# A change to a kernel

A Trainium2 kernel in raw Bass. Each change is traced through the code before it is run; then its result is given, and at the end why.

## The inputs

From the reference program:

~~~python
D_MODEL = 1024
BATCH = 1
SEQ = 1024
DEPTH = 1
CHUNK = 64
GDN_HEADS = 4
GDN_DK = 128
GDN_DV = 128
GDN_QK = GDN_HEADS * GDN_DK
GDN_VW = GDN_HEADS * GDN_DV
CONV_K = 4
FX_HEADS = 8
FX_DH = 64
FX_W = FX_HEADS * FX_DH
Q_BLOCK = 128
PEER_HEADS = 8
PEER_NKEYS = 128
PEER_DKEY = 256
PEER_TOPK = 16
PEER_NEXPERTS = PEER_NKEYS * PEER_NKEYS
PEER_TOKEN_BLOCK = 128
DEEPNORM_ALPHA = (2.0 * DEPTH) ** 0.25
DEEPNORM_BETA = (8.0 * DEPTH) ** -0.25
IN_SIZES = (GDN_QK, GDN_QK, GDN_VW, GDN_VW, GDN_HEADS, GDN_HEADS, FX_W, FX_W, FX_W, FX_HEADS, D_MODEL, D_MODEL)
IN_WIDTH = sum(IN_SIZES)
IN_VALUE_SEGMENTS = (2, 8)
kernel_name = 'hybrid_gdn_fox_peer_deepnorm'
_drawn_inputs = setup_inputs
def setup_inputs(seed: int = 0) -> dict:
    key = jax.random.key(seed)
    ks = jax.random.split(key, 20)
    f32 = jnp.float32
    L = DEPTH
    beta = DEEPNORM_BETA
    col_scale = np.ones((IN_WIDTH,), np.float32)
    off = np.cumsum((0,) + IN_SIZES)
    for seg in IN_VALUE_SEGMENTS:
        col_scale[off[seg]:off[seg + 1]] = beta
    nrm = jax.random.normal
    x = nrm(ks[0], (BATCH, SEQ, D_MODEL), f32)
    w_in = nrm(ks[1], (L, D_MODEL, IN_WIDTH), f32) * (D_MODEL ** -0.5) * jnp.asarray(col_scale)
    gdn_conv_w = nrm(ks[2], (L, CONV_K, 2 * GDN_QK + GDN_VW), f32) * (CONV_K ** -0.5)
    gdn_a_log = jnp.log(jax.random.uniform(ks[3], (L, GDN_HEADS), f32, 1.0, 16.0))
    dt = jnp.exp(jax.random.uniform(ks[4], (L, GDN_HEADS), f32, math.log(1e-3), math.log(1e-1)))
    gdn_dt_bias = dt + jnp.log(-jnp.expm1(-dt))
    gdn_norm_w = 1.0 + 0.02 * nrm(ks[5], (L, GDN_DV), f32)
    fox_f_bias = 2.0 + 0.1 * nrm(ks[6], (L, FX_HEADS), f32)
    w_out_gdn = nrm(ks[7], (L, GDN_VW, D_MODEL), f32) * (GDN_VW ** -0.5) * beta
    w_out_fox = nrm(ks[8], (L, FX_W, D_MODEL), f32) * (FX_W ** -0.5) * beta
    w_o = nrm(ks[9], (L, D_MODEL, D_MODEL), f32) * (D_MODEL ** -0.5) * beta
    ln1_g = 1.0 + 0.02 * nrm(ks[10], (L, D_MODEL), f32)
    ln1_b = 0.02 * nrm(ks[11], (L, D_MODEL), f32)
    peer_wq = nrm(ks[12], (L, D_MODEL, PEER_HEADS * PEER_DKEY), f32) * (D_MODEL ** -0.5)
    peer_keys = nrm(ks[13], (L, PEER_HEADS, 2, PEER_NKEYS, PEER_DKEY // 2), f32) * ((PEER_DKEY // 2) ** -0.5)
    peer_u = nrm(ks[14], (L, PEER_NEXPERTS, D_MODEL), f32) * (D_MODEL ** -0.5)
    peer_v = nrm(ks[15], (L, PEER_NEXPERTS, D_MODEL), f32) * beta
    ln2_g = 1.0 + 0.02 * nrm(ks[16], (L, D_MODEL), f32)
    ln2_b = 0.02 * nrm(ks[17], (L, D_MODEL), f32)
    return {'x': x, 'w_in': w_in, 'gdn_conv_w': gdn_conv_w, 'gdn_a_log': gdn_a_log, 'gdn_dt_bias': gdn_dt_bias, 'gdn_norm_w': gdn_norm_w, 'fox_f_bias': fox_f_bias, 'w_out_gdn': w_out_gdn, 'w_out_fox': w_out_fox, 'w_o': w_o, 'ln1_g': ln1_g, 'ln1_b': ln1_b, 'peer_wq': peer_wq, 'peer_keys': peer_keys, 'peer_u': peer_u, 'peer_v': peer_v, 'ln2_g': ln2_g, 'ln2_b': ln2_b}
def setup_inputs(seed=0):
    import zlib
    import numpy as np
    out = dict(_drawn_inputs(seed))
    spreads = {}
    factors = {'gdn_norm_w': 4.391, 'fox_f_bias': 35.928, 'ln2_g': 8.16, 'ln2_b': 8.214}
    for name, (base, spread) in spreads.items():
        noise = np.random.default_rng([zlib.crc32(name.encode()), seed]).standard_normal(out[name].shape)
        drawn = base * np.exp(spread * noise) if base else spread * noise
        out[name] = __import__('jax').numpy.asarray(drawn.astype(out[name].dtype))
    for name, factor in factors.items():
        out[name] = (out[name] * factor).astype(out[name].dtype)
    return out
~~~

## The kernel

This version passes the check below. Parts that the changes do not touch are left out, as marked.

~~~python
import concourse.bass as bass
from concourse import mybir
from contextlib import ExitStack
F32 = mybir.dt.float32
U32 = mybir.dt.uint32
ALU = mybir.AluOpType
ACT = mybir.ActivationFunctionType
AX = mybir.AxisListType
D = 1024
SEQ = 1024
P = 128
KB = D // P
T = 512
HALVES = SEQ // T
TT = T // P
GH = 4
FH = 8
FD = 64
PH = 8
TOPK = 16
ALPHA = 2.0 ** 0.25
NEG = -3.0e38
ROWS = 96
BETA0, FOX0 = 32, 64
LEVELS = 6
UNIT = 2
UNITS = TOPK // UNIT
GROUPS = TT * PH
ARENA = 19000
I_QKV, I_Z, I_SM, I_FQK, I_FV, I_MIX, I_WO, I_PQ = 0, 12, 13, 14, 22, 23, 31, 33
ITEMS = 49
def build(nc, x, xT, w_qkv, w_z, w_sm, w_fqk, w_fv, w_mix, w_out, w_pq, conv_w, bias96, alog96,
          norm_w, ln, experts, out):
    ctx = ExitStack()
    with ctx:
        def sb(name, shape, dt=F32):
            return ctx.enter_context(nc.sbuf_tensor(name, shape, dt))
        def sem(name):
            return ctx.enter_context(nc.semaphore(name))
        def sems(name, n=2):
            return [sem(f"{name}{i}") for i in range(n)]
        def dram(name, *shape):
            return nc.dram_tensor(name, list(shape), F32, kind="Internal").ap()
        B = [ctx.enter_context(nc.psum_tensor(f"bank{i}", [P, 512], F32)) for i in range(8)]
        BY = B[6:8]
# ... lines 46 to 81 left out
            def __init__(self, at):
                self.at = at
            def take(self, *shape, rows=P):
                n = 1
                for s in shape:
                    n *= s
                v = arena[0:rows, self.at:self.at + n]
                self.at += n
                assert self.at <= ARENA, self.at
                if len(shape) == 2:
                    v = v.rearrange("p (a b) -> p a b", a=shape[0])
                if len(shape) == 3:
                    v = v.rearrange("p (a b c) -> p a b c", a=shape[0], b=shape[1])
                return v
# ... lines 96 to 117 left out
        MS = r.take(2, GH, P)
# ... lines 119 to 135 left out
        mixT = r.take(KB, T)
# ... lines 137 to 146 left out
        h1T = r.take(KB, T)
        st, mv = r.take(2, 6), r.take(2)
        r = Region(after_h1)
        qp = r.take(2, T)
# ... lines 151 to 160 left out
        s_w = sems("s_w")
        s_wdone = sem("s_wdone")
# ... lines 163 to 179 left out
        s_pq, s_pqe, s_scr, s_sce, s_top = sems("s_pq"), sems("s_pqe"), sems("s_scr"), sems("s_sce"), sems("s_top")
# ... lines 181 to 186 left out
        block = ctx.enter_context(nc.Block())
        def item(n, w):
            return wslot[:, n % 2, 0:w * 128].rearrange("p (k c) -> p k c", k=w)
        def wide(n):
            return wslot[:, n % 2, :].rearrange("p (k c) -> p k c", k=KB)
        def flat(v):
            return v.rearrange("p a b -> p (a b)")
        def slots(hf, u):
            if hf == 0 or u < 4:
                return [ringA[:, UNIT * (u % 4) + k, :] for k in range(UNIT)]
            return [ringB[:, UNIT * (u - 4) + k, :] for k in range(UNIT)]
        def uses(hf, b, u):
            if hf == 0:
                return u % 4, 2 * b + u // 4
            return (u, b + 2 * GROUPS) if u < 4 else (u, b)
        def two_before(hf, b, u):
            r, used = uses(hf, b, (u - 2) % UNITS)
            return (r, used) if u >= 2 else (r, used - (2 if hf == 0 else 1))
        @block.sync
        def _(sp):
# ... lines 207 to 211 left out
            def load(n, dst, src, i=0):
                if n >= 2:
                    sp.wait_ge(s_wdone, n - 1 + 2 * i)
                sp.dma_start(dst, src).then_inc(s_w[n % 2], 16)
            def load_pairs(first, w, src, at, count):
                with sp.Fori(0, count // 2) as i:
                    for j in range(2):
                        n = first + at + j
                        load(n, item(n, w), src[bass.ds(2 * i + (at + j), 1)].rearrange("a p k c -> p (a k) c"), i)
            for hf in range(HALVES):
                n0 = ITEMS * hf
                half = slice(hf * T, (hf + 1) * T)
                if hf:
                    sp.wait_ge(s_sel, PH * hf)
                    sp.wait_ge(s_h1st, 16 * hf)
                sp.dma_start(xTs, xT[:, half].rearrange("(k p) t -> p k t", p=P)).then_inc(s_xT, 16)
# ... lines 228 to 259 left out
                W = T * (hf + 1)
# ... lines 261 to 275 left out
                for j in range(2):
                    load(n0 + I_WO + j, wide(n0 + I_WO + j), w_out[j])
                sp.wait_ge(s_wdone, n0 + I_WO)
                for j in range(2):
                    sp.wait_ge(s_mix[j], 1 + 4 * (hf + 1))
# ... lines 281 to 290 left out
        def _(pool):
# ... lines 292 to 331 left out
            for hf in range(HALVES):
                def stage(b):
                    pool.tensor_copy(istage[:, :], eidx[:, hf, :, :, :].rearrange("p t h k -> p (t h) k")
                                     [:, bass.ds(b, 1), :].rearrange("p a k -> p (a k)")).then_inc(s_stage, 1)
                def gates(b):
                    pool.tensor_copy(gcur[:, :], gate[:, hf, :, :, :].rearrange("p t h k -> p (t h) k")
                                     [:, bass.ds(b, 1), :].rearrange("p a k -> p (a k)")).then_inc(s_stage, 1)
# ... lines 339 to 351 left out
                def weigh(b, u):
                    k = slice(UNIT * u, UNIT * (u + 1))
                    pool.wait_ge(s_gel, UNITS * b + (UNITS * GROUPS * hf + u + 1))
                    pool.tensor_tensor(wgt[:, k], gel[:, k], gcur[:, k], ALU.mult).then_inc(s_wgt, 1)
                ahead = 4 if hf == 0 else UNITS
                pool.wait_ge(s_sel, PH * (hf + 1))
                if hf:
                    pool.wait_ge(s_h1st, 16 * (hf + 1))
                    pool.wait_ge(s_wdone, ITEMS * HALVES)
                pool.wait_ge(s_idx, 2 * UNITS * GROUPS * hf) if hf else None
                stage(0)
                pool.wait_ge(s_stage, 2 * GROUPS * hf + 1)
# ... lines 364 to 388 left out
        def _(act):
# ... lines 390 to 394 left out
            act.activation(alog_c[:, :], alog_c[:, :], ACT.Exp).then_inc(s_cst2, 1)
            def gelu(hf, b, u):
                k = slice(UNIT * u, UNIT * (u + 1))
                act.wait_ge(s_dot, UNITS * b + (UNITS * GROUPS * hf + u + 1))
                act.activation(gel[:, k], dots[:, k], ACT.Gelu).then_inc(s_gel, 1)
            def diags(hf, b, u):
                act.wait_ge(s_wgt, UNITS * b + (UNITS * GROUPS * hf + u + 2))
                r, used = two_before(hf, b, u)
                act.wait_ge(s_pv[r], used + 2)
                for c in range(UNIT * u, UNIT * (u + 1)):
                    last = act.activation(diag[:, c % (2 * UNIT), :], ident[:, :], ACT.Copy, scale=wgt[:, c:c + 1])
                last.then_inc(s_diag, 1)
            def peer(hf, b, u0, u1, d0=None, d1=None):
                d0, d1 = (u0, u1) if d0 is None else (d0, d1)
                for u in range(min(u0, d0), UNITS + 2):
                    if u0 <= u < u1:
                        gelu(hf, b, u)
                    if d0 <= u - 1 < d1:
                        diags(hf, b, u - 1)
            def load_h(tile):
                act.dma_start(h_cur[:, :], d_h1[bass.ds(tile * P, P), :]).then_inc(s_hc, 16)
            def tile_end(tile, more=True):
                act.wait_ge(s_yv, tile + 1)
                act.activation(pmv[:, 1:2], pmv[:, 1:2], ACT.Sqrt).then_inc(s_ys, 1)
                if more:
                    load_h(tile + 1)
                act.wait_ge(s_y, tile + 1)
                act.dma_start(out[bass.ds(tile * P, P), :], Y[:, :]).then_inc(s_out, 16)
            for hf in range(HALVES):
# ... lines 424 to 429 left out
                with act.Fori(0, 3) as i:
                    for j in range(4):
                        r, c = j % 2, 2 * i + (j // 2 + 6 * hf)
                        act.wait_ge(s_wdone, 4 * i + (n0 + j + 1))
                        act.wait_ge(s_conv[r], 1 + c)
                        act.activation(raw[:, r, 3:T + 3], B[r][:, :], ACT.Copy).then_inc(s_raw[r], 1)
                        if on and j:
                            diags(0, i, 2 * j - 1)
# ... lines 438 to 463 left out
                act.activation(rowsT[:, :, :], B[5][:, 0:TT * ROWS].rearrange("p (a b) -> p a b", a=TT),
                               ACT.Copy).then_inc(s_rTe, 1)
                if on:
                    peer(0, 3, 4, 8)
                with act.Fori(0, 2) as i:
                    for j in range(4):
                        r = j % 2
                        act.wait_ge(s_wdone, 4 * i + (n0 + I_FQK + j + 1))
                        act.wait_ge(s_fst[r], 32 * i + (16 + 160 * hf + 96 + 16 * (j // 2)))
                        act.activation(fst[:, r, :], B[r][:, :], ACT.Copy,
                                       scale=(FD ** -0.5 if r == 0 else 1.0)).then_inc(s_fev[r], 1)
                        act.wait_ge(s_fev[r], 2 * i + (2 + j // 2 + 4 * hf))
                        act.dma_start(d_fqk[bass.ds(4 * i + j, 1), :, half].rearrange("a p t -> p (a t)"),
# ... lines 477 to 479 left out
                for tt in range(TT):
                    act.wait_ge(s_nat, 16 * hf + 4 + tt + 1)
                    act.activation(fvs[:, tt, :], B[2 + tt % 2][:, :], ACT.Copy).then_inc(s_natev[tt % 2], 1)
                    if on:
                        peer(0, 6, 2 * tt, 2 * tt + 2)
# ... lines 485 to 490 left out
                with act.Fori(0, TT) as c:
# ... lines 492 to 500 left out
                    act.activation(egc, colS[:, 0:GH], ACT.Exp)
                    act.activation(vt, qkvt[:, 8:12, :], ACT.Copy).then_inc(g["exps"], 1)
                    if on:
                        gelu(0, 8 + 2 * c, 0)
# ... lines 505 to 510 left out
                    act.wait_ge(g["t0p"], tau)
                    act.activation(flat(Tm), B[1][:, :], ACT.Copy).then_inc(g["t0"], 1)
                    for l in range(LEVELS):
                        act.wait_ge(g["lp"], c * LEVELS + (TT * hf * LEVELS + l + 2))
                        act.activation(flat(Pm), B[4][:, :], ACT.Copy).then_inc(g["lpe"], 1)
                        if on:
                            gelu(0, 8 + 2 * c, l + 1)
                            diags(0, 8 + 2 * c, l)
                    if on:
                        gelu(0, 8 + 2 * c, 7)
                        diags(0, 8 + 2 * c, 6)
                        diags(0, 8 + 2 * c, 7)
                    act.wait_ge(g["wu"], tau)
                    act.activation(flat(wT), B[1][:, :], ACT.Copy).then_inc(g["wte"], 1)
                    if on:
                        peer(0, 9 + 2 * c, 0, 2)
                    act.wait_ge(g["o"], tau)
                    act.activation(flat(o), B[4][:, :], ACT.Copy)
                    act.drain()
                    act.activation(osq, o, ACT.Square).then_inc(g["osq"], 1)
# ... lines 531 to 535 left out
                    act.activation(oTg[:, :, bass.ds(c * P, P)],
                                   B[0][:, :].rearrange("p (a b) -> p a b", a=GH), ACT.Copy).then_inc(g["oT"], 1)
                    if on:
                        peer(0, 9 + 2 * c, 5, 8)
                if on:
                    tile_end(1)
                with act.Fori(0, FH // 2) as i:
                    it = i + 4 * hf
                    def softmax(m):
                        nk = 4 * hf + m % 4 + 1
                        act.wait_ge(s_sc[m % 2], 4 * it + (m // 2 + 2))
                        act.activation(sx[:, m % 2, 0:nk * P], sx[:, m % 2, 0:nk * P], ACT.Exp,
                                       bias=nm[:, m % 2:m % 2 + 1],
                                       accum_out=rsum[:, m % 2:m % 2 + 1]).then_inc(s_ex[m % 2], 1)
                    softmax(0)
                    for m in range(8):
                        if m < 7:
                            softmax(m + 1)
                        if on and m:
                            gelu(0, 16 + i, m - 1)
                            if m >= 2:
                                diags(0, 16 + i, m - 2)
                        nk = 4 * hf + m % 4 + 1
                        act.wait_ge(s_T, 8 * it + (m + 2))
                        act.wait_ge(s_O, 8 * it + (m + 1))
                        for k0 in range(0, nk, 4):
                            k1 = min(nk, k0 + 4)
                            last = act.activation(flat(pT[:, k0:k1, :]), B[4 + k0 // 4][:, 0:(k1 - k0) * P], ACT.Copy)
                        last.then_inc(s_Te, 1)
                    if on:
                        gelu(0, 16 + i, 7)
                        diags(0, 16 + i, 6)
                        diags(0, 16 + i, 7)
                for tt in range(TT):
                    act.wait_ge(s_OT, 4 * hf + tt + 1)
                    act.activation(oTf[:, :, tt * P:(tt + 1) * P],
                                   B[4 + tt % 2][:, :].rearrange("p (a b) -> p a b", a=4), ACT.Copy).then_inc(s_OTe, 1)
                with act.Fori(0, 4) as i:
                    for j in range(2):
                        it = i + (4 * hf + 1)
                        act.wait_ge(s_ga[j], it)
                        act.wait_ge(s_mix[j], it)
                        act.activation(sg[:, j, 0, :], B[3 * j][:, :], ACT.Sigmoid).then_inc(s_sga[j], 1)
                        act.wait_ge(s_gb2[j], it)
                        act.activation(sg[:, j, 1, :], B[3 * j + 2][:, :], ACT.Sigmoid).then_inc(s_sg[j], 1)
                        if on:
                            peer(0, 20 + i, *((0, 2), (2, 8))[j])
                if on:
                    tile_end(2)
                for tt in range(TT):
                    act.wait_ge(s_var, 4 * hf + tt + 1)
                    act.activation(mv[:, 1:2], mv[:, 1:2], ACT.Sqrt).then_inc(s_std, 1)
                for tt in range(TT):
                    act.wait_ge(s_hT, 4 * hf + tt + 1)
                    for k in range(2):
                        last = act.activation(h1T[:, 4 * k:4 * k + 4, tt * P:(tt + 1) * P],
                                              B[2 * (tt % 2) + k][:, :].rearrange("p (a b) -> p a b", a=4), ACT.Copy)
                    last.then_inc(s_hTe, 1)
                with act.Fori(0, PH) as i:
                    it = i + (PH * hf + 1)
                    for j in range(2):
                        act.wait_ge(s_pq[j], it)
                        act.activation(qp[:, j, :], B[j][:, :], ACT.Copy).then_inc(s_pqe[j], 1)
                    for j in range(2):
                        act.wait_ge(s_scr[j], it)
                        act.wait_ge(s_top[j], it)
                        act.activation(sc[:, j, :, :], B[2 + j][:, :].rearrange("p (a b) -> p a b", a=TT),
                                       ACT.Copy).then_inc(s_sce[j], 1)
                        if on:
                            peer(0, 24 + i, 2 * j, 2 * j + 2)
                    act.wait_ge(s_gx, it)
                    act.activation(bv, bv, ACT.Exp).then_inc(s_gxe, 1)
                    if on:
                        peer(0, 24 + i, 4, 8)
                if on:
                    tile_end(3, more=False)
            act.wait_ge(s_h1st, 32)
            for u in (2, 3):
                act.wait_ge(s_pv[u], 2 * GROUPS + 1)
            with act.Fori(0, TT) as t:
                load_h(t + TT)
                with act.Fori(0, PH) as h:
                    peer(1, t * PH + h, 0, UNITS)
                tile_end(t + TT, more=False)
        @block.vector
        def _(dve):
# ... lines 622 to 629 left out
            def top16(vals, v16, i16):
                dve.max(v16[:, 0:8], vals)
                dve.drain()
                dve.max_index(i16[:, 0:8].bitcast(U32), v16[:, 0:8], vals)
                dve.drain()
                dve.match_replace(vals, v16[:, 0:8], vals, NEG)
                dve.drain()
                dve.max(v16[:, 8:16], vals)
                dve.drain()
                dve.max_index(i16[:, 8:16].bitcast(U32), v16[:, 8:16], vals)
            def layernorm(v, gb, stats, mean_var, s_v, s_s, s_val):
                for k in range(2):
                    dve.bn_stats(stats[:, k, :], v[:, k * 512:(k + 1) * 512])
                dve.drain()
                dve.bn_aggr(mean_var[:, 0:2], flat(stats[:, :, :]))
                dve.drain()
                dve.tensor_scalar(mean_var[:, 1:2], mean_var[:, 1:2], 1e-5, None, ALU.add).then_inc(s_v, 1)
                dve.wait_ge(s_s, s_val)
                dve.reciprocal(mean_var[:, 1:2], mean_var[:, 1:2])
                dve.drain()
                dve.tensor_scalar(v, v, mean_var[:, 0:1], mean_var[:, 1:2], ALU.subtract, ALU.mult)
                dve.drain()
                dve.tensor_tensor(v, v, gb[:, 0, :], ALU.mult)
                dve.drain()
                return dve.tensor_tensor(v, v, gb[:, 1, :], ALU.add)
            def peer(hf, b, u0, u1):
                for u in range(u0, u1):
                    r, used = uses(hf, b, u)
                    dve.wait_ge(s_gat[r], 16 * UNIT * used + 16 * UNIT)
                    for n, slot in enumerate(slots(hf, u)):
                        c = UNIT * u + n
                        last = dve.tensor_tensor_reduce(
                            out=slot[:, 0:D], in0=slot[:, 0:D], in1=h_cur[:, :], scale=1.0, scalar=0.0,
                            op0=ALU.mult, op1=ALU.add, accum_out=dots[:, c:c + 1])
                    last.then_inc(s_dot, 1)
            def tile_start(tile):
                dve.wait_ge(s_hc, 16 * tile + 16)
                dve.memset(pmv[:, 0:1], 0.0)
            def tile_end(tile):
                dve.wait_ge(s_tile, tile + 1)
                for k in range(2):
                    dve.bn_stats(pst[:, k, :], BY[k][:, :])
                dve.drain()
                dve.bn_aggr(pmv[:, 0:2], flat(pst[:, :, :]))
                dve.drain()
                dve.tensor_scalar(pmv[:, 1:2], pmv[:, 1:2], 1e-5, None, ALU.add).then_inc(s_yv, 1)
                dve.wait_ge(s_ys, tile + 1)
                dve.reciprocal(pmv[:, 1:2], pmv[:, 1:2])
                dve.drain()
                dve.wait_ge(s_out, 16 * tile + 16)
                for k in range(2):
                    last = dve.tensor_scalar(Y[:, k * 512:(k + 1) * 512], BY[k][:, :], pmv[:, 0:1], pmv[:, 1:2],
                                             ALU.subtract, ALU.mult)
                last.then_inc(s_yadd, 1)
                dve.drain()
                dve.tensor_tensor(Y[:, :], Y[:, :], ln2B[:, 0, :], ALU.mult)
                dve.drain()
                dve.tensor_tensor(Y[:, :], Y[:, :], ln2B[:, 1, :], ALU.add).then_inc(s_y, 1)
            for hf in range(HALVES):
# ... lines 689 to 712 left out
                if on:
                    peer(0, 3, 0, 4)
                dve.wait_ge(s_wdone, n0 + I_SM + 1)
                V, A, E, U, L, XS = sm
                dve.tensor_scalar(V, B[4][0:ROWS, :], bias_c[:, :], None, ALU.add)
# ... lines 718 to 854 left out
                with dve.Fori(0, FH // 2) as i:
                    it = i + 4 * hf
                    def scores(m):
                        j, qt, r = m // 4, m % 4, m % 2
                        nk = 4 * hf + qt + 1
                        if qt == 0:
                            dve.wait_ge(s_att[j], 64 * it + 64)
                            dve.tensor_tensor(cBd, cB[:, j, hf * T:(hf + 1) * T].rearrange("p (a b) -> p a b", a=TT),
                                              negup[:, None, :].to_broadcast([P, TT, P]), ALU.add)
                            dve.drain()
                        dve.wait_ge(s_S[r], 4 * it + (m // 2 + 1))
                        dve.wait_ge(s_T, 8 * it + max(m, 1))
                        n_full = (nk - 1) * P
                        for k0 in range(0, n_full, 512):
                            k1 = min(n_full, k0 + 512)
                            dve.tensor_tensor(sx[:, r, k0:k1], B[2 * r + k0 // 512][:, 0:k1 - k0], cB[:, j, k0:k1],
                                              ALU.subtract)
                        off = n_full % 512
                        dve.tensor_tensor(sx[:, r, n_full:n_full + P], B[2 * r + n_full // 512][:, off:off + P],
                                          cBd[:, qt, :], ALU.subtract)
                        dve.drain()
                        dve.tensor_reduce(nm[:, r:r + 1], sx[:, r, 0:nk * P], AX.X, ALU.max, negate=True).then_inc(s_sc[r], 1)
                    scores(0)
                    for m in range(8):
                        if m < 7:
                            scores(m + 1)
                        j, qt, r = m // 4, m % 4, m % 2
                        dve.wait_ge(s_O, 8 * it + (m + 2))
                        dve.reciprocal(rinv[:, r:r + 1], rsum[:, r:r + 1])
                        dve.drain()
                        dve.tensor_scalar(Osb[:, qt, bass.ds(i * P + FD * j, FD)], B[4][:, 0:FD], rinv[:, r:r + 1],
                                          None, ALU.mult).then_inc(s_Oe, 1)
                        if qt == 3:
                            dve.drain().then_inc(s_attd[j], 1)
                        if on:
                            peer(0, 16 + i, m, m + 1)
                with dve.Fori(0, 4) as i:
                    for j in range(2):
                        dve.drain()
                        dve.wait_ge(s_sg[j], i + (4 * hf + 1))
                        dve.wait_ge(s_wdone, 2 * i + (n0 + I_MIX + j + 1))
                        for k in range(2):
                            dve.tensor_tensor(mt[:, k, :], sg[:, j, k, :], B[3 * j + 1 - k][:, :], ALU.mult)
                        dve.drain()
                        dve.tensor_tensor(flat(mixT[:, bass.ds(2 * i + j, 1), :]), mt[:, 0, :], mt[:, 1, :],
                                          ALU.add).then_inc(s_mix[j], 1)
                        if on:
                            peer(0, 20 + i, 4 * j, 4 * j + 4)
                if on:
                    tile_end(2)
                    tile_start(3)
                dve.wait_ge(s_xn, 48 * (hf + 1))
                for nh in range(2):
                    for tt in range(TT):
                        dve.wait_ge(s_nat, 16 * hf + 8 + 4 * nh + tt + 1)
                        dve.scalar_tensor_tensor(h1[:, tt, nh * 512:(nh + 1) * 512], xn[:, tt, nh * 512:(nh + 1) * 512],
                                                 ALPHA, B[2 + tt % 2][:, :], ALU.mult, ALU.add).then_inc(s_natev[tt % 2], 1)
                dve.drain()
                for tt in range(TT):
                    layernorm(h1[:, tt, :], ln1B, st, mv, s_var, s_std, 4 * hf + tt + 1).then_inc(s_h1, 1)
                    dve.drain()
                with dve.Fori(0, PH) as i:
                    for j in range(2):
                        dve.wait_ge(s_sce[j], i + (PH * hf + 2))
                        dve.memset(tv[:, j, :, :], NEG)
                        dve.drain()
                        for tt in range(TT):
                            top16(sc[:, j, tt, :], tv[:, j, tt, :], ti[:, j, tt, :])
                        dve.drain()
                        dve.tensor_copy(tf[:, j, :, :], ti[:, j, :, :].bitcast(U32)).then_inc(s_top[j], 1)
                        if on:
                            peer(0, 24 + i, 2 * j, 2 * j + 2)
                    dve.drain()
                    for tt in range(TT):
                        dve.tensor_tensor(cand[:, tt, :].rearrange("p (a b) -> p a b", a=TOPK),
                                          tv[:, 0, tt, :, None].to_broadcast([P, TOPK, TOPK]),
                                          tv[:, 1, tt, None, :].to_broadcast([P, TOPK, TOPK]), ALU.add)
                    dve.drain()
                    for tt in range(TT):
                        top16(cand[:, tt, :], bv[:, tt, :], bi[:, tt, :])
                    dve.drain()
                    dve.tensor_scalar(ba.bitcast(U32), bi.bitcast(U32), 4, None, ALU.logical_shift_right)
                    dve.tensor_scalar(bb.bitcast(U32), bi.bitcast(U32), 15, None, ALU.bitwise_and)
                    for tt in range(TT):
                        dve.tensor_scalar(gsum[:, tt:tt + 1], bv[:, tt, 0:1], 1.0, None, ALU.mult)
                    dve.drain()
                    for tt in range(TT):
                        last = dve.tensor_scalar(bv[:, tt, :], bv[:, tt, :], gsum[:, tt:tt + 1], None, ALU.subtract)
                    last.then_inc(s_gx, 1)
                    if on:
                        peer(0, 24 + i, 4, 6)
                    for src, f, k in ((ba, fa, 0), (bb, fb, 1)):
                        dve.tensor_copy(f, src.bitcast(U32))
                        dve.drain()
                        dve.tensor_tensor(eq, flat(f)[:, :, None].to_broadcast([P, TT * TOPK, TOPK]),
                                          iota16[:, None, :].to_broadcast([P, TT * TOPK, TOPK]), ALU.is_equal)
                        dve.drain()
                        for tt in range(TT):
                            e = eq[:, tt * TOPK:(tt + 1) * TOPK, :]
                            dve.tensor_tensor(e, e, tf[:, k, tt, None, :].to_broadcast([P, TOPK, TOPK]), ALU.mult)
# ... lines 955 to 957 left out
                    dve.scalar_tensor_tensor(eidx[:, hf, :, bass.ds(i, 1), :].rearrange("p t a k -> p t (a k)"),
                                             fa, float(P), fb, ALU.mult, ALU.add)
                    dve.wait_ge(s_gxe, i + (PH * hf + 1))
                    dve.tensor_reduce(gsum, bv, AX.X, ALU.add)
                    dve.drain()
                    dve.reciprocal(gsum, gsum)
                    dve.drain()
                    dve.tensor_tensor(gate[:, hf, :, bass.ds(i, 1), :].rearrange("p t a k -> p t (a k)"), bv,
                                      gsum[:, :, None].to_broadcast([P, TT, TOPK]), ALU.mult).then_inc(s_sel, 1)
                    dve.drain()
                    if on:
                        peer(0, 24 + i, 6, 8)
                if on:
                    tile_end(3)
            with dve.Fori(0, TT) as t:
                tile_start(t + TT)
                with dve.Fori(0, PH) as h:
                    peer(1, t * PH + h, 0, UNITS)
                tile_end(t + TT)
        @block.tensor
        def _(pe):
            pe.wait_ge(s_const, 1)
            def peer(hf, b, u0, u1):
                for u in range(u0, u1):
                    pe.wait_ge(s_diag, UNITS * b + (UNITS * GROUPS * hf + u + 2))
                    r, used = uses(hf, b, u)
                    for m, slot in enumerate(slots(hf, u)):
                        c = UNIT * u + m
                        for n in range(2):
                            last = pe.matmul(BY[n][:, :], diag[:, c % (2 * UNIT), :],
                                             slot[:, D + n * 512:D + (n + 1) * 512],
                                             start=False, stop=False)
                    last.then_inc(s_pv[r], 1)
            def tile_start(tile):
                pe.wait_ge(s_hc, 16 * tile + 16)
                pe.wait_ge(s_yadd, tile + 1)
                for n in range(2):
                    pe.matmul(BY[n][:, :], alphaI[:, :], h_cur[:, n * 512:(n + 1) * 512], start=True, stop=False)
            def tile_end():
                for n in range(2):
                    last = pe.matmul(BY[n][:, :], zrow[:, :], h_cur[0:1, 0:512], start=False, stop=True)
                last.then_inc(s_tile, 1)
            def block_mm(bank, w, rhs, nk=KB, k0=0):
                for k in range(nk):
                    last = pe.matmul(bank[:, :], w[:, k0 + k, :], rhs[:, k, :], start=(k == 0), stop=(k == nk - 1))
                return last
            def natural(n, call, hf, lhs, between=None):
                pe.wait_ge(s_w[n % 2], 16 * (n // 2 + 1))
                w = wide(n)
                for tt in range(TT):
                    pe.wait_ge(s_natev[tt % 2], 8 * hf + 2 * call + tt // 2)
                    for k in range(KB):
                        last = pe.matmul(B[2 + tt % 2][:, :], lhs[:, k, tt * P:(tt + 1) * P], w[:, k, :],
                                         start=(k == 0), stop=(k == KB - 1))
                    last.then_inc(s_nat, 1)
                    if between:
                        between(tt)
                pe.drain().then_inc(s_wdone, 1)
            def transpose4(bank, src):
                for h in range(4):
                    last = pe.transpose(bank[:, h * P:(h + 1) * P], src[:, h, :], ident[:, :])
                return last
            def heads(bank, lhs, rhs):
                for h in range(GH):
                    last = pe.matmul(bank[:, h * P:(h + 1) * P], lhs[:, h, :], rhs[:, h, :], start=True, stop=True)
                return last
            for hf in range(HALVES):
# ... lines 1025 to 1029 left out
                with pe.Fori(0, 3) as i:
                    for j in range(4):
                        n = n0 + j
                        pe.wait_ge(s_w[n % 2], 32 * i + 16 * (n // 2 + 1))
                        pe.wait_ge(s_raw[j % 2], 2 * i + (1 + j // 2 + 6 * hf))
                        block_mm(B[j % 2], item(n, 8), xTs).then_inc(s_wdone, 1)
                        if on and j:
                            peer(0, i, 2 * j - 2, 2 * j)
# ... lines 1038 to 1040 left out
                n = n0 + I_SM
                pe.wait_ge(s_w[n % 2], 16 * (n // 2 + 1))
                w = wslot[:, n % 2, 0:KB * ROWS].rearrange("p (k c) -> p k c", k=KB)
                for k in range(KB):
                    last = pe.matmul(B[4][0:ROWS, :], w[:, k, :], xTs[:, k, :], start=(k == 0), stop=(k == KB - 1))
                last.then_inc(s_wdone, 1)
                if on:
                    peer(0, 3, 3, 4)
# ... lines 1049 to 1057 left out
                with pe.Fori(0, 2) as i:
                    for j in range(4):
                        n = n0 + I_FQK + j
                        pe.wait_ge(s_w[n % 2], 32 * i + 16 * (n // 2 + 1))
                        pe.wait_ge(s_fev[j % 2], 2 * i + (1 + j // 2 + 4 * hf))
                        block_mm(B[j % 2], item(n, 8), xTs).then_inc(s_wdone, 1)
                        if on and j:
                            peer(0, 4 + i, 2 * j - 2, 2 * j)
# ... lines 1066 to 1131 left out
                with pe.Fori(0, FH // 2) as i:
                    it = i + 4 * hf
                    def qk_scores(m):
                        j, qt, r = m // 4, m % 4, m % 2
                        nk = 4 * hf + qt + 1
                        if qt == 0:
                            pe.wait_ge(s_att[j], 64 * it + 64)
                        pe.wait_ge(s_sc[r], 4 * it + (m // 2 + 1))
                        for k0 in range(0, nk * P, 512):
                            k1 = min(nk * P, k0 + 512)
                            last = pe.matmul(B[2 * r + k0 // 512][:, 0:k1 - k0], qh[:, j, qt * P:(qt + 1) * P],
                                             kh[:, j, k0:k1], start=True, stop=True)
                        last.then_inc(s_S[r], 1)
                    qk_scores(0)
                    for m in range(8):
# ... lines 1147 to 1149 left out
                        nk = 4 * hf + qt + 1
                        pe.wait_ge(s_ex[r], 4 * it + (m // 2 + 1))
                        pe.wait_ge(s_Te, 8 * it + (m + 1))
                        pe.wait_ge(s_Oe, 8 * it + (m + 1))
                        for k in range(nk):
                            last = pe.transpose(B[4 + k // 4][:, (k % 4) * P:(k % 4 + 1) * P],
                                                sx[:, r, k * P:(k + 1) * P], ident[:, :])
                        last.then_inc(s_T, 1)
                        if on and m >= 2:
                            peer(0, 16 + i, m - 2, m - 1)
                        pe.wait_ge(s_Te, 8 * it + (m + 2))
                        for k in range(nk):
                            last = pe.matmul(B[4][:, 0:FD], pT[:, k, :], vh[:, j, k, :], start=(k == 0), stop=(k == nk - 1))
# ... lines 1163 to 1172 left out
                with pe.Fori(0, 4) as i:
                    for j in range(2):
                        n = n0 + I_MIX + j
                        it = i + (4 * hf + 1)
                        pe.wait_ge(s_w[n % 2], 16 * i + 16 * (n // 2 + 1))
                        pe.wait_ge(s_mix[j], it)
                        w = item(n, 24)
                        block_mm(B[3 * j], w, xTm).then_inc(s_ga[j], 1)
                        block_mm(B[3 * j + 1], w, oTg, nk=4, k0=16)
                        block_mm(B[3 * j + 2], w, xTm, k0=8).then_inc(s_gb2[j], 1)
                        if on and j:
                            peer(0, 20 + i, 0, 2)
                        pe.wait_ge(s_sga[j], it)
                        block_mm(B[3 * j], w, oTf, nk=4, k0=20).then_inc(s_wdone, 1)
                    if on:
                        peer(0, 20 + i, 2, 8)
                if on:
                    tile_end()
                    tile_start(3)
                for j in range(2):
                    pe.wait_ge(s_mix[j], 1 + 4 * (hf + 1))
                for nh in range(2):
                    natural(n0 + I_WO + nh, 2 + nh, hf, mixT)
                for k in range(2):
                    pe.wait_ge(s_natev[k], 8 * (hf + 1))
                for tt in range(TT):
                    pe.wait_ge(s_h1, 4 * hf + tt + 1)
                    if tt >= 2:
                        pe.wait_ge(s_hTe, 4 * hf + tt - 1)
                    for k in range(2):
                        last = transpose4(B[2 * (tt % 2) + k],
                                          h1[:, tt, k * 512:(k + 1) * 512].rearrange("p (a b) -> p a b", a=4))
                    last.then_inc(s_hT, 1)
                pe.wait_ge(s_hTe, 4 * (hf + 1))
                with pe.Fori(0, PH) as i:
                    for j in range(2):
                        n = n0 + I_PQ + j
                        pe.wait_ge(s_w[n % 2], 16 * i + 16 * (n // 2 + 1))
                        pe.wait_ge(s_pqe[j], i + (PH * hf + 1))
                        block_mm(B[j], item(n, 9), h1T).then_inc(s_pq[j], 1)
                    for j in range(2):
                        n = n0 + I_PQ + j
                        pe.wait_ge(s_pqe[j], i + (PH * hf + 2))
                        pe.wait_ge(s_sce[j], i + (PH * hf + 1))
                        for tt in range(TT):
                            last = pe.matmul(B[2 + j][:, tt * P:(tt + 1) * P], qp[:, j, tt * P:(tt + 1) * P],
                                             item(n, 9)[:, 8, :], start=True, stop=True)
                        last.then_inc(s_scr[j], 1)
                    pe.drain().then_inc(s_wdone, 2)
                    if on:
                        peer(0, 24 + i, 0, 8)
                if on:
                    tile_end()
            with pe.Fori(0, TT) as t:
                tile_start(t + TT)
                with pe.Fori(0, PH) as h:
                    peer(1, t * PH + h, 0, UNITS)
                tile_end()
def kernel(x, w_in, gdn_conv_w, gdn_a_log, gdn_dt_bias, gdn_norm_w, fox_f_bias, w_out_gdn, w_out_fox,
           w_o, ln1_g, ln1_b, peer_wq, peer_keys, peer_u, peer_v, ln2_g, ln2_b):
# ... lines 1233 to 1235 left out
    def blocks(w, width):
        k, n = w.shape
        return np.ascontiguousarray(w.reshape(k // 128, 128, n // width, width).transpose(2, 1, 0, 3))
# ... lines 1239 to 1247 left out
    alog[0:4, 0] = gdn_a_log[0]
    keys = np.asarray(peer_keys)[0].reshape(16, 128, 128).transpose(0, 2, 1)[:, :, None, :]
    arrays = {
        "x": np.asarray(x)[0],
# ... lines 1252 to 1270 left out
    aps = {k: nc.dram_tensor("in_" + k, v.shape, mybir.dt.from_np(v.dtype), kind="ExternalInput").ap()
           for k, v in arrays.items()}
    out = nc.dram_tensor("out", (SEQ, D), F32, kind="ExternalOutput").ap()
# ... lines 1274 to 1277 left out
~~~

## The check

Each version is built for the chip and then run in the instruction-level simulator with its race detector on. The run must end, and the outputs must be finite and agree with the reference within bounds. A version can fail by a data race, a semaphore race, a deadlock, NaN or inf, wrong values, a read of memory that it has not written, or a refusal by the build. The simulator fills memory that was never written with NaN and refuses most reads of bytes that still belong to an earlier tile.

## Change 1, to the kernel above

~~~diff
--- before.py
+++ after.py
@@ -549,12 +549,12 @@
                                        accum_out=rsum[:, m % 2:m % 2 + 1]).then_inc(s_ex[m % 2], 1)
                     softmax(0)
                     for m in range(8):
-                        if m < 7:
-                            softmax(m + 1)
                         if on and m:
                             gelu(0, 16 + i, m - 1)
                             if m >= 2:
                                 diags(0, 16 + i, m - 2)
+                        if m < 7:
+                            softmax(m + 1)
                         nk = 4 * hf + m % 4 + 1
                         act.wait_ge(s_T, 8 * it + (m + 2))
                         act.wait_ge(s_O, 8 * it + (m + 1))
@@ -576,12 +576,15 @@
                         act.wait_ge(s_ga[j], it)
                         act.wait_ge(s_mix[j], it)
                         act.activation(sg[:, j, 0, :], B[3 * j][:, :], ACT.Sigmoid).then_inc(s_sga[j], 1)
+                        if on:
+                            peer(0, 20 + i, 2 * j, 2 * j + 2)
                         act.wait_ge(s_gb2[j], it)
                         act.activation(sg[:, j, 1, :], B[3 * j + 2][:, :], ACT.Sigmoid).then_inc(s_sg[j], 1)
-                        if on:
-                            peer(0, 20 + i, *((0, 2), (2, 8))[j])
+                        if on and j:
+                            peer(0, 20 + i, 4, 8)
                 if on:
                     tile_end(2)
+                    peer(0, 24, 0, 8)
                 for tt in range(TT):
                     act.wait_ge(s_var, 4 * hf + tt + 1)
                     act.activation(mv[:, 1:2], mv[:, 1:2], ACT.Sqrt).then_inc(s_std, 1)
@@ -591,22 +594,35 @@
                         last = act.activation(h1T[:, 4 * k:4 * k + 4, tt * P:(tt + 1) * P],
                                               B[2 * (tt % 2) + k][:, :].rearrange("p (a b) -> p a b", a=4), ACT.Copy)
                     last.then_inc(s_hTe, 1)
-                with act.Fori(0, PH) as i:
+                def queries(i, j):
+                    act.wait_ge(s_pq[j], i + (PH * hf + 1))
+                    act.activation(qp[:, j, :], B[j][:, :], ACT.Copy).then_inc(s_pqe[j], 1)
+                def keys(i, last):
+                    run = on and not last
                     it = i + (PH * hf + 1)
-                    for j in range(2):
-                        act.wait_ge(s_pq[j], it)
-                        act.activation(qp[:, j, :], B[j][:, :], ACT.Copy).then_inc(s_pqe[j], 1)
                     for j in range(2):
                         act.wait_ge(s_scr[j], it)
                         act.wait_ge(s_top[j], it)
                         act.activation(sc[:, j, :, :], B[2 + j][:, :].rearrange("p (a b) -> p a b", a=TT),
                                        ACT.Copy).then_inc(s_sce[j], 1)
-                        if on:
-                            peer(0, 24 + i, 2 * j, 2 * j + 2)
+                    for j in range(2):
+                        if run:
+                            gelu(0, 25 + i, 2 * j)
+                            diags(0, 25 + i, 2 * j)
+                            gelu(0, 25 + i, 2 * j + 1)
+                        if not last:
+                            queries(i + 1, j)
+                        if run:
+                            diags(0, 25 + i, 2 * j + 1)
                     act.wait_ge(s_gx, it)
                     act.activation(bv, bv, ACT.Exp).then_inc(s_gxe, 1)
-                    if on:
-                        peer(0, 24 + i, 4, 8)
+                    if run:
+                        peer(0, 25 + i, 4, 8)
+                for j in range(2):
+                    queries(0, j)
+                with act.Fori(0, PH - 1) as i:
+                    keys(i, False)
+                keys(PH - 1, True)
                 if on:
                     tile_end(3, more=False)
             act.wait_ge(s_h1st, 32)
@@ -878,6 +894,8 @@
                     for m in range(8):
                         if m < 7:
                             scores(m + 1)
+                        if on:
+                            peer(0, 16 + i, m, m + 1)
                         j, qt, r = m // 4, m % 4, m % 2
                         dve.wait_ge(s_O, 8 * it + (m + 2))
                         dve.reciprocal(rinv[:, r:r + 1], rsum[:, r:r + 1])
@@ -886,10 +904,10 @@
                                           None, ALU.mult).then_inc(s_Oe, 1)
                         if qt == 3:
                             dve.drain().then_inc(s_attd[j], 1)
-                        if on:
-                            peer(0, 16 + i, m, m + 1)
                 with dve.Fori(0, 4) as i:
                     for j in range(2):
+                        if on:
+                            peer(0, 20 + i, 4 * j, 4 + 2 * j)
                         dve.drain()
                         dve.wait_ge(s_sg[j], i + (4 * hf + 1))
                         dve.wait_ge(s_wdone, 2 * i + (n0 + I_MIX + j + 1))
@@ -898,22 +916,26 @@
                         dve.drain()
                         dve.tensor_tensor(flat(mixT[:, bass.ds(2 * i + j, 1), :]), mt[:, 0, :], mt[:, 1, :],
                                           ALU.add).then_inc(s_mix[j], 1)
-                        if on:
-                            peer(0, 20 + i, 4 * j, 4 * j + 4)
+                    if on:
+                        peer(0, 20 + i, 6, 8)
                 if on:
                     tile_end(2)
                     tile_start(3)
+                    peer(0, 24, 0, 4)
                 dve.wait_ge(s_xn, 48 * (hf + 1))
                 for nh in range(2):
                     for tt in range(TT):
                         dve.wait_ge(s_nat, 16 * hf + 8 + 4 * nh + tt + 1)
                         dve.scalar_tensor_tensor(h1[:, tt, nh * 512:(nh + 1) * 512], xn[:, tt, nh * 512:(nh + 1) * 512],
                                                  ALPHA, B[2 + tt % 2][:, :], ALU.mult, ALU.add).then_inc(s_natev[tt % 2], 1)
+                        if on and nh:
+                            peer(0, 24, 4 + tt, 5 + tt)
                 dve.drain()
                 for tt in range(TT):
                     layernorm(h1[:, tt, :], ln1B, st, mv, s_var, s_std, 4 * hf + tt + 1).then_inc(s_h1, 1)
                     dve.drain()
-                with dve.Fori(0, PH) as i:
+                def keys(i, last):
+                    run = on and not last
                     for j in range(2):
                         dve.wait_ge(s_sce[j], i + (PH * hf + 2))
                         dve.memset(tv[:, j, :, :], NEG)
@@ -922,8 +944,8 @@
                             top16(sc[:, j, tt, :], tv[:, j, tt, :], ti[:, j, tt, :])
                         dve.drain()
                         dve.tensor_copy(tf[:, j, :, :], ti[:, j, :, :].bitcast(U32)).then_inc(s_top[j], 1)
-                        if on:
-                            peer(0, 24 + i, 2 * j, 2 * j + 2)
+                        if run:
+                            peer(0, 25 + i, 2 * j, 2 * j + 2)
                     dve.drain()
                     for tt in range(TT):
                         dve.tensor_tensor(cand[:, tt, :].rearrange("p (a b) -> p a b", a=TOPK),
@@ -941,8 +963,8 @@
                     for tt in range(TT):
                         last = dve.tensor_scalar(bv[:, tt, :], bv[:, tt, :], gsum[:, tt:tt + 1], None, ALU.subtract)
                     last.then_inc(s_gx, 1)
-                    if on:
-                        peer(0, 24 + i, 4, 6)
+                    if run:
+                        peer(0, 25 + i, 4, 6)
                     for src, f, k in ((ba, fa, 0), (bb, fb, 1)):
                         dve.tensor_copy(f, src.bitcast(U32))
                         dve.drain()
@@ -965,8 +987,11 @@
                     dve.tensor_tensor(gate[:, hf, :, bass.ds(i, 1), :].rearrange("p t a k -> p t (a k)"), bv,
                                       gsum[:, :, None].to_broadcast([P, TT, TOPK]), ALU.mult).then_inc(s_sel, 1)
                     dve.drain()
-                    if on:
-                        peer(0, 24 + i, 6, 8)
+                    if run:
+                        peer(0, 25 + i, 6, 8)
+                with dve.Fori(0, PH - 1) as i:
+                    keys(i, False)
+                keys(PH - 1, True)
                 if on:
                     tile_end(3)
             with dve.Fori(0, TT) as t:
@@ -1179,20 +1204,24 @@
                         w = item(n, 24)
                         block_mm(B[3 * j], w, xTm).then_inc(s_ga[j], 1)
                         block_mm(B[3 * j + 1], w, oTg, nk=4, k0=16)
+                        if on and j:
+                            peer(0, 20 + i, 2, 4)
                         block_mm(B[3 * j + 2], w, xTm, k0=8).then_inc(s_gb2[j], 1)
-                        if on and j:
-                            peer(0, 20 + i, 0, 2)
                         pe.wait_ge(s_sga[j], it)
                         block_mm(B[3 * j], w, oTf, nk=4, k0=20).then_inc(s_wdone, 1)
-                    if on:
-                        peer(0, 20 + i, 2, 8)
+                        if on:
+                            peer(0, 20 + i, *((0, 2), (4, 8))[j])
                 if on:
                     tile_end()
                     tile_start(3)
                 for j in range(2):
                     pe.wait_ge(s_mix[j], 1 + 4 * (hf + 1))
                 for nh in range(2):
-                    natural(n0 + I_WO + nh, 2 + nh, hf, mixT)
+                    natural(n0 + I_WO + nh, 2 + nh, hf, mixT,
+                            (lambda tt: peer(0, 24, tt + 4 * nh - 1, tt + 4 * nh) if tt or nh else None)
+                            if on else None)
+                if on:
+                    peer(0, 24, 7, 8)
                 for k in range(2):
                     pe.wait_ge(s_natev[k], 8 * (hf + 1))
                 for tt in range(TT):
@@ -1204,23 +1233,32 @@
                                           h1[:, tt, k * 512:(k + 1) * 512].rearrange("p (a b) -> p a b", a=4))
                     last.then_inc(s_hT, 1)
                 pe.wait_ge(s_hTe, 4 * (hf + 1))
-                with pe.Fori(0, PH) as i:
+                def queries(i, j):
+                    n = n0 + I_PQ + j
+                    pe.wait_ge(s_w[n % 2], 16 * i + 16 * (n // 2 + 1))
+                    pe.wait_ge(s_pqe[j], i + (PH * hf + 1))
+                    block_mm(B[j], item(n, 9), h1T).then_inc(s_pq[j], 1)
+                def keys(i, j):
+                    n = n0 + I_PQ + j
+                    pe.wait_ge(s_pqe[j], i + (PH * hf + 2))
+                    pe.wait_ge(s_sce[j], i + (PH * hf + 1))
+                    for tt in range(TT):
+                        last = pe.matmul(B[2 + j][:, tt * P:(tt + 1) * P], qp[:, j, tt * P:(tt + 1) * P],
+                                         item(n, 9)[:, 8, :], start=True, stop=True)
+                    last.then_inc(s_scr[j], 1)
+                    if j:
+                        pe.drain().then_inc(s_wdone, 2)
+                for step in (queries, keys):
                     for j in range(2):
-                        n = n0 + I_PQ + j
-                        pe.wait_ge(s_w[n % 2], 16 * i + 16 * (n // 2 + 1))
-                        pe.wait_ge(s_pqe[j], i + (PH * hf + 1))
-                        block_mm(B[j], item(n, 9), h1T).then_inc(s_pq[j], 1)
-                    for j in range(2):
-                        n = n0 + I_PQ + j
-                        pe.wait_ge(s_pqe[j], i + (PH * hf + 2))
-                        pe.wait_ge(s_sce[j], i + (PH * hf + 1))
-                        for tt in range(TT):
-                            last = pe.matmul(B[2 + j][:, tt * P:(tt + 1) * P], qp[:, j, tt * P:(tt + 1) * P],
-                                             item(n, 9)[:, 8, :], start=True, stop=True)
-                        last.then_inc(s_scr[j], 1)
-                    pe.drain().then_inc(s_wdone, 2)
-                    if on:
-                        peer(0, 24 + i, 0, 8)
+                        step(0, j)
+                with pe.Fori(0, PH - 1) as i:
+                    for m, step in enumerate((queries, keys)):
+                        for j in range(2):
+                            if on:
+                                peer(0, 25 + i, 2 * m + j, 2 * m + j + 1)
+                            step(i + 1, j)
+                    if on:
+                        peer(0, 25 + i, 4, 8)
                 if on:
                     tile_end()
             with pe.Fori(0, TT) as t:
~~~

### Trace

1. Hunks in order.
 - ACT attention: `softmax(m + 1)` moves below `gelu(0, 16 + i, m - 1)` and `diags(0, 16 + i, m - 2)`. It touches sx, nm, rsum, s_ex, s_gel, s_diag.
 - ACT mix: `peer(0, 20 + i, 2 * j, 2 * j + 2)` goes between the two sigmoids; units 4 to 7 follow the second for j=1. `peer(0, 24, 0, 8)` is added after `tile_end(2)`.
 - ACT queries: split into `queries(i, j)` and `keys(i, last)`; queries run one trip ahead; PEER block becomes 25+i over PH-1 trips (qp, sc, bv, B0 to B3).
 - DVE attention: `peer(0, 16 + i, m, m + 1)` moves before the s_O wait.
 - DVE mix: units 0 to 3 before j=0, 4 and 5 before j=1, 6 and 7 after.
 - DVE W_O: block 24, units 0 to 3 before, 4 to 7 in the nh=1 trips. DVE top-k: `keys(i, last)`, block 25+i.
 - PE mix: units 0,1 after j=0, units 2,3 before gb2[1], units 4 to 7 after j=1.
 - PE W_O: block 24 through `between`; unit 7 after.
 - PE queries: queries and keys rotated, block 25+i.

2. The unit chain. Gather feeds DVE `dots` (s_gat), ACT `gelu` waits s_dot, Pool `weigh` waits s_gel, ACT `diags` waits s_wgt and s_pv of the unit two before, PE waits s_diag. With `uses` giving u % 4 in half 0, a gather of unit U reuses the slot of U-4. Pool's interleaving of gathers and weighs is left out; the strict case, weigh(u) behind pv(u-1), is also used below. Counts stay monotone because each engine still handles units in order.

3. Attention: can ACT stall on gelu before softmax? At ACT m, gelu(m-1) needs DVE unit m-1, placed in DVE trip m-1 after scores(m) and before its s_O wait. Its gather needs pv(m-5), from PE trip m-3. diags(m-2) needs pv(m-4), PE trip m-2, and in the strict case pv(m-3), PE trip m-1. PE trip m issues unit m-2 after transposing m, which needs only s_ex of softmax(m), already run in ACT trip m-1 (or `softmax(0)`). Only then does PE wait s_Te for m, which ACT reaches after diags and softmax(m+1). softmax(m+1) needs scores(m+1), whose s_T count 8*it+m+1 is T of m-1. Trips m=0, m=4 and m=7 close likewise: at m=7 DVE's unit 7 needs pv(3), issued at PE m=5. PE lines 1147-1149 and 1163-1172 are partly left out.

4. Do rsum and nm stay ordered? softmax(m+2) overwrites rsum[m%2]; it waits s_sc of scores(m+2), which DVE issues in trip m+1, after reciprocal(m) and a drain. The Osb write still precedes `dve.drain().then_inc(s_attd[j], 1)`. Both orders hold by these waits.

5. Mix, trip i, block b=20+i. PE j=0 computes ga, B1, gb2[0], then waits sga[0]. ACT gives sga[0] before peer(0,2), so PE proceeds through wdone to units 0,1. ACT diags(1) may need pv(0); PE reaches that without sg[0]. DVE units 0 to 3 need the previous block's pv 4 to 7, issued by PE at the end of trip i-1. For i=0 the block 19 tail sits in left-out PE lines, but units run in order and no printed mix line has it.
 DVE j=0 then takes sg[0] and wdone. DVE units 4,5 need pv 0,1, from PE j=0. ACT j=1: sga[1], gelu 2,3 and diags 2,3. PE issues units 2,3 after ga[1] and before gb2[1], and their diags come from ACT before its gb2[1] wait. No cycle arises there. ACT units 4 to 7 need DVE 6,7, which follow mix[1]; that needs sg[1], which ACT has already issued, and wdone, which PE issues before units 4 to 7. The last trip, i=3, is the same, and PE `tile_end` follows unit 7 of block 23.

6. Mix banks: j uses B[3j] to B[3j+2]; PEER uses B6 and B7. Overwriting B[3j] still waits sga[j], the next trip waits s_mix[j]. mt is rewritten after `dve.drain()`, still in place after the moved peer.

7. Block 24. ACT `tile_end(2)` issues `load_h(3)`; PE and DVE `tile_start(3)` wait s_hc before block 24, and PE also s_yadd 4. DVE does units 0 to 3 first (slots freed by block 23's units 4 to 7). PE, nh=0: tt=0 none, tt=1 unit 0, tt=2 unit 1, tt=3 unit 2; nh=1: units 3,4,5,6; then 7.
 ACT peer issues gelu(u) ahead of diags(u-1), so PE unit 3 needs gelu(4), hence DVE unit 4. That unit is after the nh=1, tt=0 evacuation. Is this circular? s_nat for that tile is incremented before `between(tt)`, so DVE gets it; slot 0 needs pv(24,0), done at nh=0. The same holds for PE 4/DVE 5, 5/6 and 6/7. ACT evacuates nothing in these calls; the DVE does. Thus ACT sitting in peer(24) blocks no matmul. The lambda's nh is called within the same trip, and its None is harmless. PE unit 7 precedes the s_natev waits, and ACT reaches s_var afterwards.

8. Query pipeline, semaphores. s_pqe, s_sce and s_top have waits offset by 1. PE queries(i+1,j) waits s_pqe ≥ i+1+PH*hf+1, the evacuation of query i. keys(i+1,j) waits s_pqe for i+1 and s_sce for i. First: queries(0), keys(0); trips 0..6 do i+1 = 1..7; total eight. ACT: queries(0) plus seven inside, keys eight. DVE: seven plus one, so s_sel still gains 8.

9. qp: does ACT's early queries(i+1,j) overwrite qp while PE keys(i,j) reads it? ACT keys(i) waits `s_scr[j]` for both j first, which the last keys matmul increments. B[j] is rewritten after s_pqe, B[2+j] after s_sce. Weights: queries(i+1) waits s_w at 16*(i+1) more; the load needs s_wdone, raised by 2 on the drain at keys(i,1), after every reader of both slots. No load depends on something later.

10. Query deadlock trace, block 25+i. ACT: sce both, gelu0, diags0, gelu1, queries(i+1,0), diags1. PE unit 0 then queries(i+1,0): diag0 is available, so s_pq arrives. PE unit 1 needs diags1, which follows that query's copy. Then gelu2, diags2, gelu3, queries(i+1,1), diags3; PE issued unit 1, queries(i+1,1), unit 2 in that order, so s_pq[1] arrives. DVE units 0 to 3 follow s_top of each j and need the previous block's pv 4 to 7, from PE's preceding trip (block 24 for i=0).
 DVE s_gx comes before units 4,5. ACT Exp, then gelu 4,5; gelu 6 needs DVE 6, after s_gxe. DVE 6,7 need pv 2,3; PE reaches those since keys(i+1,0) needs s_pqe(i+1) and s_sce(i), both issued. Trip i=6 uses block 31; then keys(7) alone and `tile_end(3)`.

11. Names: DVE `keys` reassigns its parameter `last`, but `run` is computed on the first line and nothing tests `last` afterwards. ACT `keys` does not reassign it. bv is exponentiated after s_gx as before; the hidden DVE lines 955-957 are not moved. No operand shape or memory is new.

12. Other cross-block buffers: diag is reused after two units, closed by `act.wait_ge(s_pv[r], used + 2)`. dots of block b+1 is written after a gather that follows pv of later units, hence after gelu of b. Values are unchanged by reordering, since B6/B7 accumulation keeps its unit order and only `tile_start` uses start=True.

13. Weighing: no cycle or unordered pair was found. The riskiest new access is ACT's early qp write, closed by `act.wait_ge(s_scr[j], it)`; the tightest wait is PE unit 3 of block 24, closed by s_nat preceding `between(tt)`. The residual risk is Pool's left-out order. The forecast is a pass.

Verdict before the run: it passes the check (chance of passing: 88 in 100).

### Result

The version passed the check.

## Why change 1 passed

A near version deadlocked:

~~~text
DeadlockException: Deadlock detected!
simulate(): machine quiescent with 36 timeline(s) still parked — deadlock:
  core 0 I-2712: parked on SemWait { wait: SyncWait { sync_type: semaphore, id: 210, ant_name: Some("s_dot"), wait_mode: sem_ge_imm, wait_value: Some(197), wait_reg: None }, receive_overhead_ns: 8 }
  core 0 I-4863: parked on SemWait { wait: SyncWait { sync_type: semaphore, id: 115, ant_name: Some("s_nat"), wait_mode: sem_ge_imm, wait_value: Some(29), wait_reg: None }, receive_overhead_ns: 7 }
[cut]
~~~

From that version to this one:

~~~diff
--- before.py
+++ after.py
@@ -1219,5 +1219,5 @@
                 for nh in range(2):
                     natural(n0 + I_WO + nh, 2 + nh, hf, mixT,
-                            (lambda tt: peer(0, 24, tt + 3 * nh, tt + 3 * nh + 1) if tt or not nh else None)
+                            (lambda tt: peer(0, 24, tt + 4 * nh - 1, tt + 4 * nh) if tt or nh else None)
                             if on else None)
                 if on:
~~~

It holds because PE takes unit 3 of block 24 after the matmuls that DVE needs before unit 4. It could most easily have broken there. ACT's `peer(0, 24, 0, 8)` issues `gelu` of unit 4 before `diags` of unit 3. DVE's `peer(0, 24, 4 + tt, 5 + tt)` runs unit 4 only after evacuating tile tt=0 of nh=1. The new lambda, `tt + 4 * nh - 1`, gives PE units 0, 1, 2 at nh=0 and unit 3 at nh=1, tt=0, after `last.then_inc(s_nat, 1)`.

The near version used `tt + 3 * nh`, so PE reached unit 3 at nh=0, tt=3. The message fits. `s_dot` 197 = 8·24 + 4 + 1 is ACT's `gelu` of unit 4, and `s_nat` 29 = 16 + 8 + 4 + 0 + 1 is DVE waiting for nh=1, tt=0 in the second half. PE's wait is cut from the message; likely it is `s_diag` for unit 3. The cycle is PE on `diags` 3, ACT on dot 4, DVE on PE's next matmuls.

The deciding rule is in the code: each engine's program runs its waits in order, so a wait blocks everything listed after it.

On a chip. No chip run of this version is shown, and a pass in the simulator leaves that open.

The trace in hindsight. Step 7 decided it: it names "PE unit 3 needs gelu(4), hence DVE unit 4" and closes it with `s_nat` incremented before `between(tt)`. One sentence of that step is false: "ACT sitting in peer(24) blocks no matmul". PE waits `s_diag` inside `between`, ahead of its next matmuls, so ACT does hold them back: unit 2's `diags`, behind `gelu` of unit 3, gates the nh=1, tt=0 matmuls. The near version hung that way. The conclusion survives because DVE does units 0 to 3 before any W_O evacuation, and because each of PE's units 3 to 6 comes after the `s_nat` increment that DVE needs before the next unit. Step 3 is also wrong that transposing m "needs only s_ex of softmax(m)": PE waits `s_Te` and `s_Oe` at `8 * it + (m + 1)` there too. The pass shows that these two waits close no cycle. Steps 2, 3 and 5 rested partly on left-out Pool and PE lines; the pass settles those doubts for the simulator.

To carry over. When work is interleaved between matmul tiles on three engines, find for each inserted unit which later unit another engine must handle first, and check that this later unit does not wait for a matmul queued behind the inserted one.
